# A change to a kernel

A Trainium2 kernel in raw Bass. Each change is traced through the code before it is run; then its result is given, and at the end why.

## The inputs

From the reference program:

~~~python
D_MODEL = 2048
BATCH = 1
SEQ = 256
DEPTH = 1
DEC_BATCH = 8
DEC_SEQ = 16
PAST_LEN = 256
CHUNK = 64
D_POOL = D_MODEL // 4
POOL_WINDOWS = (2, 4, 8, 16)
N_POOL_GROUPS = len(POOL_WINDOWS)
POOL_GROUP = D_POOL // N_POOL_GROUPS
POOL_HIST = max(POOL_WINDOWS) - 1
D_ATTN = D_MODEL - D_POOL
HEAD_DIM = 64
V_DIM = 2 * HEAD_DIM
N_HEADS = D_ATTN // V_DIM
ROT_DIM = HEAD_DIM // 4
ROPE_THETA = 500000.0
Q_BLOCK = 128
D_IN = D_POOL + 3 * D_ATTN
PEER_HEADS = 8
N_KEYS = 128
N_EXPERTS = N_KEYS * N_KEYS
D_KEY = 256
D_HALF = D_KEY // 2
PEER_TOPK = 16
PEER_BLOCK = 128
EPS = 1e-6
kernel_name = "hybrid_pool_diffattn_peer_stream_step"
_drawn_inputs = setup_inputs
def setup_inputs(seed: int = 0) -> dict:
    key = jax.random.key(seed)
    ks = jax.random.split(key, 24)
    f32 = jnp.float32
    nrm = lambda k, shp: jax.random.normal(k, shp, f32)
    return {
        "x_prompt": nrm(ks[0], (BATCH, SEQ, D_MODEL)),
        "x_sample": nrm(ks[1], (DEC_BATCH, DEC_SEQ, D_MODEL)),
        "cache_k": nrm(ks[2], (DEPTH, DEC_BATCH, PAST_LEN, N_HEADS, 2, HEAD_DIM)),
        "cache_v": nrm(ks[3], (DEPTH, DEC_BATCH, PAST_LEN, N_HEADS, V_DIM)),
        "state_pool": nrm(ks[4], (DEPTH, DEC_BATCH, POOL_HIST, D_POOL)),
        "norm1_g": 1.0 + 0.02 * nrm(ks[5], (DEPTH, D_MODEL)),
        "w_in": nrm(ks[6], (DEPTH, D_MODEL, D_IN)) * D_MODEL ** -0.5,
        "w_pool": nrm(ks[7], (DEPTH, N_POOL_GROUPS, POOL_GROUP, POOL_GROUP)) * POOL_GROUP ** -0.5,
        "pool_scale": 1.0 + 0.02 * nrm(ks[8], (DEPTH, D_POOL)),
        "q_norm_g": 1.0 + 0.02 * nrm(ks[9], (DEPTH, HEAD_DIM)),
        "k_norm_g": 1.0 + 0.02 * nrm(ks[10], (DEPTH, HEAD_DIM)),
        "lambda_q1": 0.1 * nrm(ks[11], (DEPTH, HEAD_DIM)),
        "lambda_k1": 0.1 * nrm(ks[12], (DEPTH, HEAD_DIM)),
        "lambda_q2": 0.1 * nrm(ks[13], (DEPTH, HEAD_DIM)),
        "lambda_k2": 0.1 * nrm(ks[14], (DEPTH, HEAD_DIM)),
        "subln_g": 1.0 + 0.02 * nrm(ks[15], (DEPTH, V_DIM)),
        "w_out": nrm(ks[16], (DEPTH, D_MODEL, D_MODEL)) * D_MODEL ** -0.5,
        "norm2_g": 1.0 + 0.02 * nrm(ks[17], (DEPTH, D_MODEL)),
        "w_pq": nrm(ks[18], (DEPTH, D_MODEL, PEER_HEADS * D_KEY)) * D_MODEL ** -0.5,
        "sub_keys": nrm(ks[19], (DEPTH, 2, N_KEYS, D_HALF)) * D_HALF ** -0.5,
        "u_tab": nrm(ks[20], (DEPTH, N_EXPERTS, D_MODEL)) * D_MODEL ** -0.5,
        "v_tab": nrm(ks[21], (DEPTH, N_EXPERTS, D_MODEL)) * PEER_HEADS ** -0.5,
    }
def setup_inputs(seed=0):
    import zlib
    import numpy as np
    out = dict(_drawn_inputs(seed))
    spreads = {}
    factors = {'pool_scale': 50.08, 'q_norm_g': 2.983, 'subln_g': 36.058, 'norm2_g': 19.117}
    for name, (base, spread) in spreads.items():
        noise = np.random.default_rng([zlib.crc32(name.encode()), seed]).standard_normal(out[name].shape)
        drawn = base * np.exp(spread * noise) if base else spread * noise
        out[name] = __import__('jax').numpy.asarray(drawn.astype(out[name].dtype))
    for name, factor in factors.items():
        out[name] = (out[name] * factor).astype(out[name].dtype)
    return out
~~~

## The kernel

This version passes the check below. Parts that the changes do not touch are left out, as marked.

~~~python
import math
from contextlib import ExitStack
import numpy as np
import concourse.bass as bass
from concourse import mybir
P = 128
D = 2048
KC = D // P
SEQ, DEC_B, DEC_S, PAST = 256, 8, 16, 256
NT = (SEQ + DEC_B * DEC_S) // P
T = NT * P
DPOOL, DATT, HEADS, HD, VD = 512, 1536, 12, 64, 128
# ... lines 13 to 19 left out
QS = HD ** -0.5
NEG = -3.0e38
W = 512
KQ = 4
# ... lines 24 to 35 left out
TU = SEQ
# ... lines 37 to 57 left out
C_ID, C_IOTA, C_ROPE, C_PM, C_SM, C_SEL, C_CV, C_INV = 0, 128, 256, 304, 368, 608, 736, 738
C_AD = C_INV + 64
C_END = C_AD + 6
# ... lines 61 to 84 left out
def hybrid_layer(nc, I, O):
# ... lines 86 to 89 left out
    with ctx:
# ... lines 91 to 94 left out
        def at(name, kb, shape, dt=F32):
            return nc.alloc_sbuf_tensor_at(name, shape, dt, offset=base + int(kb * KB))
        xTh = at("xT_hi", 0, [P, KC, T], F32R)
        xTl = at("xT_lo", 24, [P, KC, T], F32R)
# ... lines 99 to 101 left out
        cst = at("cst", 96, [P, C_END])
        m0 = 96 + (C_END * 4) / KB
        prm = at("prm", m0, [P, 512])
        MX, WK = 101.5, 149.5
# ... lines 106 to 114 left out
        ssx = prm[:, 140:143]
        rtx = prm[:, 144:147]
        rrx = prm[:, 148:151]
        ss48 = prm[:, 152:200]
        rt48 = prm[:, 200:248]
        rr48 = prm[:, 248:296]
        so16 = prm[:, 296:312]
        ro16 = prm[:, 312:328]
        rn16 = prm[:, 328:344]
        pst = prm[:, 344:364].rearrange("p (s c) -> p s c", s=2)
        sst = prm[:, 364:370]
# ... lines 126 to 136 stand in the diff
        vc = at("v_cache", WK + 26, [P, 2, 2, GW])
        oall = at("o_all", WK + 34, [P, 16, P])
        sq = at("qk_squares", WK + 42, [P, 6 * GW])
        kTc = at("kT_cache", WK + 42, [P, 2, HG, PAST])
# ... lines 141 to 154 left out
        dT = at("pool_d", 14.25, [P, 4, T])
        ptok = at("pool_tok", 0, [P, NT, W])
        hist = at("pool_hist", WK + 42, [P, W])
        wpl = at("w_pool", WK + 44, [P, 4, P])
        hh = at("h", WK, [P, NT, D])
# ... lines 160 to 166 stand in the diff
        ti = at("top_index", WK + 51, [P, NT, 16, 16], U32)
        tf = at("top_index_f", WK + 54, [P, 16, 16])
        bv = at("best", WK + 55, [P, PH, 16])
        bi = at("best_index", WK + 40, [P, PH, 16], U32)
        bhl = at("best_hl", WK + 40.5, [P, 2, PH, 16], U32)
        bhf = at("best_hl_f", WK + 55.5, [P, 2, PH, 16])
# ... lines 173 to 176 left out
        aout = at("gelu_out", MX + 40, [P, 2, TU])
# ... lines 178 to 192 left out
        bank = [psum[:, i, :] for i in range(8)]
        pS = [psum[:, 1:3, 0:P], psum[:, 1:3, P:3 * P]]
        Gd = nc.dram_tensor("g_dense", (P, P, TD), F32, kind="Internal").ap()
        Ad = nc.dram_tensor("a_dense", (P, P, TU), F32, kind="Internal").ap()
        names = {}
        def sem(n):
            names[n] = ctx.enter_context(nc.semaphore(n))
            return names[n]
        S_const, small_in = sem("s_const"), sem("small_in")
        x_in = [sem(f"x_in{i}") for i in range(NT)]
# ... lines 203 to 210 stand in the diff
        kv_stored = sem("kv_stored")
        sT, sTe = sem("s_T"), sem("s_Te")
        p_tr, p_qkT, p_S, p_mx, p_exp, p_W, p_WT, p_WTe, p_o, p_oe = (sem("p_" + x) for x in "tr qkT S mx exp W WT WTe o oe".split())
        kc_in = [sem("k_cache_in0"), sem("k_cache_in1")]
        vc_in = [sem("v_cache_in0"), sem("v_cache_in1")]
        s_q, s_kt, s_kTe, s_S, s_mx, s_exp, s_M, s_w, s_we, s_o, s_oe = (sem("s_" + x) for x in "q kt kTe S mx exp M w we o oe".split())
        o_sq, o_ss, o_rt, o_n, o_t, o_hi, o_lo = (sem("o_" + x) for x in "sq ss rt n t hi lo".split())
        pl_in, pl_zero, pl_tr, pl_up, pl_d, pl_mm, pl_hi, pl_lo = (sem("pl_" + x) for x in "in zero tr up d mm hi lo".split())
        pool_out = sem("pool_out")
        h_in, h_done = sem("h_in"), sem("h_done")
        key_in, key_tr, key_ev, qT_rdy, qT_ev, sc_rdy, sc_ev = (sem(x) for x in "key_in key_tr key_ev qT_rdy qT_ev sc_rdy sc_ev".split())
        best_rdy, best_exp, rt_ready = (sem(x) for x in "best_rdy best_exp rt_ready".split())
        g_zero, g_scat = sem("g_zeroed"), sem("g_scattered")
        u_in = [sem(f"u_in{i}") for i in range(UR)]
        u_turn, u_hi_done, u_lo_done, u_used, gelu_done = (sem(x) for x in "u_turn u_hi u_lo u_used gelu_done".split())
        a_store = [sem("a_store0"), sem("a_store1")]
        ag_in = [sem("ag_in0"), sem("ag_in1")]
        v_in = [sem(f"v_in{i}") for i in range(VS)]
        row_in = [sem(f"row_in{i}") for i in range(NVB)]
        row_used = sem("row_used")
        urow_in = [sem(f"urow_in{i}") for i in range(NUB)]
        dot_done, dot_gelu = sem("dot_done"), sem("dot_gelu")
        w_mult, wh_done, wl_done, z_done, acc_done, y_done = (sem(x) for x in "w_mult wh_done wl_done z_done acc_done y_done".split())
        y_out = sem("y_out")
        pool_passed = sem("pool_passed")
        ident = cst[:, C_ID:C_ID + P]
# ... lines 237 to 247 left out
        def _(sp):
            def load(n, slot, parts, free):
                sp.wait_ge(free[0], free[1])
                for dst, src in parts:
                    sp.dma_start(dst, src).then_inc(raw_ready[slot], 16)
            def weight_step(n, slot, w, kq, cols):
                load(n, slot, [(raw[:, slot, k * W:(k + 1) * W], w[(kq * KQ + k) * P:(kq * KQ + k + 1) * P, cols])
# ... lines 255 to 260 stand in the diff
                weight_step(BASE_POOL + kq, kq % 2, I["w_in"][0], kq, ds(0, W))
            for nb in range(4):
                for i, kq in enumerate(W_OUT_ORDER):
                    weight_step(nb * 4 + (BASE_WOUT + i), i % 2, I["w_out"][0], kq, slice(nb * W, (nb + 1) * W))
            with sp.Fori(0, 4) as nb:
                for kq in range(4):
                    weight_step(nb * 4 + (BASE_WPQ + kq), kq % 2, I["w_pq"][0], kq, ds(nb * W, W))
            def u_load(m, slot):
                sp.dma_start(rawu[slot], u_v[:, ds(m, 1), :].rearrange("p o d -> p (o d)")).then_inc(u_in[slot], 16)
            def u_next(m, slot):
                sp.wait_ge(u_turn, m * 2 + (2 - 2 * UR))
                u_load(m, slot)
            def store_gelu(m, k):
                sp.wait_ge(gelu_done, m + 3)
                sp.dma_start(Ad[ds(m, 1), :, :].rearrange("o p x -> (o p) x"), aout[:, k, :]).then_inc(a_store[k], 16)
            sp.wait_ge(split_used, BASE_WPQ + 2)
            u_load(2, 2)
            u_load(3, 3)
            for m in range(2):
                sp.wait_ge(lo_done, BASE_U + m + 1)
# ... lines 281 to 299 left out
            sp.wait_ge(dot_done, DOTS)
            sp.wait_ge(g_scat, 16 * N_SCATTER)
            v_routes(0, 0)
            sp.wait_ge(u_turn, 2 * (P - 4) + 2)
            v_weights(2, 2)
            sp.wait_ge(u_turn, 2 * (P - 3) + 2)
# ... lines 306 to 309 left out
            sp.wait_ge(a_store[0], 16 * 64)
            sp.wait_ge(a_store[1], 16 * 64)
            with sp.Fori(1, P // VS) as it:
                for par in range(2):
                    sp.wait_ge(w_mult, it * 2 + (par - 1))
                    v_routes(it * 2 + par, par)
                    for q in range(2):
                        s = 2 * par + q
                        sp.wait_ge(lo_done, it * VS + (s + BASE_V - 1))
                        v_weights(it * VS + s, s)
            sp.wait_ge(row_used, SLOTS)
            sp.dma_start(y_rows[NT - 1], hh[:, NT - 1, :]).then_inc(y_out, 16)
            for t in range(NT - 1):
                for half in range(2):
                    sp.wait_ge(y_done, 4 * t + 2 * half + 2)
                    cols = slice(half * 2 * W, (half + 1) * 2 * W)
                    sp.dma_start(y_rows[t][:, cols], hh[:, t, cols]).then_inc(y_out, 16)
            sp.wait_ge(y_out, 16 * (1 + 2 * (NT - 1)))
            sp.wait_ge(kv_stored, NG * 96)
# ... lines 329 to 334 stand in the diff
            pool.dma_start(subg, I["subln_g"].rearrange("o c -> c o")).then_inc(small_in, 16)
            for m, nme in enumerate(("lambda_q1", "lambda_k1", "lambda_q2", "lambda_k2")):
                pool.dma_start(lin[:, m * HD:(m + 1) * HD], I[nme].broadcast_to([P, HD])).then_inc(small_in, 16)
# ... lines 338 to 344 stand in the diff
                    kv = I["cache_k"][0, b].rearrange("(c p) h m e -> p c (h m e)", p=P)
                    pool.dma_start(kc[:, b % 2, :, :], kv[:, :, ds(g * GW, GW)]).then_inc(kc_in[b % 2], 16)
                k_load(0)
                for b in range(DEC_B):
# ... lines 349 to 354 left out
                    if b == 1:
                        loop_wait(qk_ready, g * 2 + 2)
                        loop_wait(proj_free, g * 9 + (3 + 9))
# ... lines 358 to 366 left out
            pool.wait_ge(proj_free, 3 + 30)
            pool.dma_start(O["pool_prompt"][0, 0], ptok[P - HIST:P, 1, :]).then_inc(pool_out, 16)
            for b in range(DEC_B):
                pool.dma_start(O["pool_sample"][0, b], ptok[16 * b + 1:16 * b + 16, 2, :]).then_inc(pool_out, 16)
# ... lines 371 to 413 left out
            pool.wait_ge(u_used, P)
# ... lines 415 to 417 left out
        def _(act):
            A = nc.scalar.activation
            for one in (p_oe, s_kTe, s_exp, s_we, s_oe):
# ... lines 421 to 459 stand in the diff
            with act.Fori(0, NG) as g:
                def evac_block(blk, tiles=range(NT)):
# ... lines 462 to 468 stand in the diff
                    if s in (4, 8):
                        evac_block(m)
                        act.wait_ge(proj_free, g * 9 + (3 + 3 * m + 3))
                        A(sq[:, m * 3 * GW:(m + 1) * 3 * GW], qk[:, m, :, :].rearrange("p b c -> p (b c)"), ACT.Square).then_inc(q_sq, 1)
                    if s in (5, 9):
                        act.wait_ge(q_ss, g * 2 + (m + 1))
                        A(rt48[:, 24 * m:24 * m + 24], ss48[:, 24 * m:24 * m + 24], ACT.Sqrt, scale=1.0 / HD, bias=epsv).then_inc(q_rt, 1)
                def p_evac(h):
                    act.wait_ge(p_tr, g * 4 + (h + 1))
                    A(qkT[:, h % 2, :], bank[0][:, :], ACT.Copy).then_inc(p_qkT, 1)
                def p_exps(m):
# ... lines 480 to 482 left out
                    for c in range(2):
                        last = A(pP[:, qt, c, 0:nk], pS[qt][:, c, :], ACT.Exp,
                                 scale=QS, bias=pst[:, qt, 2 + c:3 + c], accum_out=pst[:, qt, 4 + c:5 + c])
                    last.then_inc(p_exp, 1)
                def p_wev(m):
                    nkt = m % 2 + 1
                    act.wait_ge(p_WT, g * 8 + (m + 2))
                    A(WTp[:, 0:nkt, :].rearrange("p a b -> p (a b)"), bank[3][:, 0:nkt * P], ACT.Copy).then_inc(p_WTe, 1)
                def p_oev(m):
                    act.wait_ge(p_o, g * 8 + (m + 1))
                    A(oall[:, m, :], bank[3][:, 0:P], ACT.Copy).then_inc(p_oe, 1)
# ... lines 494 to 508 left out
                for b in range(DEC_B):
                    act.wait_ge(s_mx, g * 8 + (b + 1))
                    act.wait_ge(s_w, g * 8 + (b + 1))
                    A(Ps[:, :], bank[6][:, 0:384], ACT.Exp, scale=QS, bias=sst[:, 1:2],
                      accum_out=sst[:, 2:3]).then_inc(s_exp, 1)
# ... lines 514 to 529 left out
                    A(oall[:, 8 + b, :], bank[7][:, 0:P], ACT.Copy).then_inc(s_oe, 1)
                act.wait_ge(s_oe, g * 8 + 9)
                act.wait_ge(p_oe, g * 8 + 9)
                A(sq[:, 0:D], oall[:, :, :].rearrange("p a b -> p (a b)"), ACT.Square).then_inc(o_sq, 1)
                act.wait_ge(o_ss, g + 1)
                A(ro16, so16, ACT.Sqrt, scale=1.0 / VD, bias=epsv).then_inc(o_rt, 1)
                split_hi(g * 12 + 15, 1)
                for i in range(4):
                    act.wait_ge(o_t, g * 4 + (i + 1))
                    if i < 2:
                        A(mixTh[:, ds(g * 4 + (4 + 2 * i), 2), 0:SEQ], bank[3 + i][:, :].rearrange("p (h t) -> p h t", h=2),
                          ACT.Copy, scale=subg).then_inc(o_hi, 1)
# ... lines 542 to 549 left out
            split_hi(BASE_WOUT, 0)
            act.wait_ge(o_lo, 13)
            act.wait_ge(kv_stored, NG * 96)
            act.dma_start(hist[0:DEC_B * HIST, :], I["state_pool"][0].rearrange("b j c -> (b j) c")).then_inc(pl_in, 16)
# ... lines 554 to 560 stand in the diff
            split_hi(BASE_WOUT + 1, 1)
            act.wait_ge(pl_zero, 1)
            for gg in range(4):
                act.wait_ge(pl_tr, gg + 1)
                A(ub[:, gg, 16:272], bank[3 + gg][:, 0:256], ACT.Copy)
                A(ub[:, gg, 272:528].rearrange("p (b s) -> p b s", b=8)[:, :, 16:32],
                  bank[3 + gg][:, 256:384].rearrange("p (b s) -> p b s", b=8), ACT.Copy).then_inc(pl_up, 1)
            act.wait_ge(pl_tr, 5)
            for gg in range(4):
                last = A(ub[:, gg, 272:528].rearrange("p (b s) -> p b s", b=8)[:, :, 1:16],
                         bank[7][:, gg * 120:(gg + 1) * 120].rearrange("p (b s) -> p b s", b=8), ACT.Copy)
            last.then_inc(pl_up, 1)
            split_hi(BASE_WOUT + 2, 0)
            split_hi(BASE_WOUT + 3, 1)
            for gg in range(4):
                act.wait_ge(pl_mm, gg + 1)
# ... lines 577 to 591 stand in the diff
                        act.wait_ge(qT_rdy, nb * 3 + sub + 1)
                    else:
                        act.wait_ge(split_used, BASE_WPQ + nb * 4 + 3 + 3)
# ... lines 595 to 600 stand in the diff
                    score_evac(s // 4 - 1)
            def u_hi(m, k):
                for g in range(2):
                    act.wait_ge(u_turn, 2 * m + g + 1)
                    if m >= 2:
# ... lines 606 to 615 stand in the diff
            for m in range(P):
                if m + 1 < P:
                    u_hi(m + 1, (m + 1) % 2)
                else:
                    act.wait_ge(dot_done, DOTS)
                    A(adot[:, :], adot[:, :], ACT.Gelu_apprx_tanh).then_inc(dot_gelu, 1)
# ... lines 622 to 628 stand in the diff
            def w_hi(j, par):
                act.wait_ge(w_mult, j + 1)
                A(wth[:, par, :, :], wt[:, par, :, :], ACT.Copy).then_inc(wh_done, 1)
# ... lines 632 to 645 left out
        def _(dve):
            V = nc.vector
            def drain():
                dve.drain()
            def refined_rsqrt(r, root, total, tmp, n):
                V.reciprocal(r, root)
                V.tensor_scalar(total, total, 1.0 / n, EPS, ALU.mult, ALU.add)
                drain()
                V.tensor_tensor(tmp, r, r, ALU.mult)
                drain()
                V.tensor_tensor(tmp, tmp, total, ALU.mult)
                drain()
                V.tensor_scalar(tmp, tmp, -0.5, 1.5, ALU.mult, ALU.add)
                drain()
                V.tensor_tensor(r, r, tmp, ALU.mult)
# ... lines 661 to 700 stand in the diff
            V.tensor_tensor(lin[:, 256:384].rearrange("p (m e) -> p m e", m=2), lv[:, :, 0, :], lv[:, :, 1, :], ALU.mult)
            drain()
            V.tensor_reduce(lamin[:, 0:2], lin[:, 256:384].rearrange("p (m e) -> p m e", m=2), AX.X, ALU.add).then_inc(lam_a, 1)
            dve.wait_ge(lam_b, 1)
            V.tensor_tensor(lamv, lame[:, 0:1], lame[:, 1:2], ALU.subtract)
            drain()
            V.tensor_scalar(lamv, lamv, LAM_INIT, None, ALU.add)
            drain()
            V.tensor_scalar(cvt, cst[:, C_CV + 1:C_CV + 2], lamv, None, ALU.mult)
            drain()
            V.tensor_tensor(cvec, cst[:, C_CV:C_CV + 1], cvt, ALU.subtract)
            drain()
            with dve.Fori(0, NG) as g:
                rope = cst[:, C_ROPE:C_PM].rearrange("p (t c e) -> p t c e", t=NT, c=2)
                tmp = sq[:, 0:4 * 192].rearrange("p (k t h e) -> p k t h e", k=4, t=NT, h=8)
                for s in range(SPLIT, 12):
# ... lines 717 to 723 left out
                    elif s in (6, 10):
# ... lines 725 to 728 left out
                        drain()
# ... lines 730 to 827 left out
            src, w = ub, 1
            dsts = [sA, sB, sA, sB]
            for g in range(4):
                lo_c = 2 * w - 1
                V.tensor_tensor(dsts[g][:, g:4, lo_c:UP], src[:, g:4, lo_c:UP], src[:, g:4, lo_c - w:UP - w], ALU.add)
                drain()
                src, w = dsts[g], 2 * w
# ... lines 835 to 837 left out
            for g in range(4):
# ... lines 839 to 846 left out
                drain()
                V.tensor_tensor(dT[:, g, 0:16], dT[:, g, 0:16], ub[:, g, 16:32], ALU.subtract).then_inc(pl_d, 1)
            split_lo(BASE_WOUT + 3, 1)
            for gg in range(4):
                dve.wait_ge(pl_hi, gg + 1)
                V.scalar_tensor_tensor(out=mixTl[:, gg, :], in0=bank[3 + gg][:, 0:T], scalar=pscale[:, gg:gg + 1],
                                       in1=mixTh[:, gg, :].bitcast(F32), op0=ALU.mult, op1=ALU.subtract).then_inc(pl_lo, 1)
            def add_residual(nb, tiles=range(NT)):
                for t in tiles:
                    wait_block(dve, t, 10 + nb, BASE_WOUT + 4 * nb + 3)
                    hs = hh[:, t, nb * W:(nb + 1) * W]
                    V.tensor_tensor(hs, bank[t][:, :], hs, ALU.add).then_inc(h_done, 1)
            dve.wait_ge(h_in, 48)
            for s in range(4, 16):
# ... lines 861 to 867 stand in the diff
                for t in range(NT):
                    for i in range(4 * nb, 4 * nb + 4):
                        k = slice(0, 8) if step < 3 else slice(8, 16)
                        one = scores[:, t, i * P:(i + 1) * P]
                        if step in (0, 3):
                            V.max(tv[:, t, i, k], one)
                        elif step in (1, 4):
                            V.max_index(ti[:, t, i, k], tv[:, t, i, k], one)
                        else:
                            V.match_replace(one, tv[:, t, i, 0:8], one, NEG)
# ... lines 878 to 891 stand in the diff
                                    ringH[:, k, cols].bitcast(F32), ALU.subtract).then_inc(u_lo_done, 1)
            tvh = tv[:, :, :, :].rearrange("p t (h c) k -> p t h c k", c=2)
            tfh = tf[:, :, :].rearrange("p (h c) k -> p h c k", c=2)
# ... lines 895 to 903 left out
            def routing_part(t, j):
# ... lines 905 to 928 left out
                else:
# ... lines 930 to 932 left out
                    drain()
                    V.reciprocal(bst[:, 1, :], bst[:, 0, :])
                    drain()
# ... lines 936 to 943 left out
                    drain()
                    V.tensor_scalar(routeU[:, t:t + 1, 2, :].rearrange("p o x -> p (o x)"), place, cst[:, C_AD + NT + t:C_AD + NT + t + 1],
                                    cst[:, C_AD + t:C_AD + t + 1], ALU.mult, ALU.add).then_inc(rt_ready, 1)
                drain()
            def dot(i):
                dve.wait_ge(urow_in[i % NUB], 16 * (i // NUB + 1))
                row = urow[i % NUB]
                V.tensor_tensor_reduce(row[:, :], row[:, :], xrow[:, :], 1.0, 0.0, ALU.mult, ALU.add, adot[:, i:i + 1]).then_inc(dot_done, 1)
            sweep(3 * N_SWEEPS - 1)
            dots = 0
            for m in range(P):
# ... lines 955 to 957 left out
                if tile_part(m):
                    n, j = tile_part(m)
                    routing_part(TILE_ORDER[n], j)
# ... lines 961 to 966 stand in the diff
            def w_lo(j):
                dve.wait_ge(wh_done, j + 1)
                V.tensor_tensor(wtl[:, j % 2, :, :], wt[:, j % 2, :, :], wth[:, j % 2, :, :].bitcast(F32), ALU.subtract).then_inc(wl_done, 1)
            def add_row(k):
                if k == 0:
                    dve.wait_ge(dot_gelu, 1)
                    V.tensor_tensor(wval[:, :], adot[:, :], route[:, NT - 1, 0, :], ALU.mult)
                    drain()
# ... lines 975 to 978 left out
                V.scalar_tensor_tensor(out=acc, in0=vrow[k % NVB][:, :], scalar=wval[:, k:k + 1], in1=acc,
                                       op0=ALU.mult, op1=ALU.add).then_inc(row_used, 1)
# ... lines 981 to 983 left out
            for m in range(P):
                dve.wait_ge(hi_done, BASE_V + m + 1)
                V.tensor_tensor(vL[m % VS], vraw[m % VS], vH[m % VS].bitcast(F32), ALU.subtract).then_inc(lo_done, 1)
# ... lines 987 to 1000 left out
        def _(pe):
            MM, TR = nc.tensor.matmul, nc.tensor.transpose
            for one in (p_WT, s_S, s_w):
                pe.sem_inc(one, 1)
            pe.sem_inc(split_used, 2)
# ... lines 1006 to 1028 stand in the diff
                if begin:
                    pe.wait_ge(*free(t))
# ... lines 1031 to 1036 stand in the diff
                    last.then_inc(split_used, 1)
                elif end:
                    last.then_inc(proj_ready, 1)
# ... lines 1040 to 1049 stand in the diff
                for s in range(AHEAD, 12):
                    for t in range(NT - 1 if s == 11 else NT):
                        w_in_tile(s, t)
                def p_trans(h):
# ... lines 1054 to 1155 left out
            def w_out_tile(i, t):
                nb, pos = divmod(i, 4)
# ... lines 1158 to 1175 left out
            for gg in range(4):
                pe.wait_ge(pl_d, gg + 1)
                MM(bank[3 + gg][:, 0:T], wpl[:, gg, :], dT[:, gg, :], start=True, stop=True).then_inc(pl_mm, 1)
            w_out_tile(2, 2)
            pe.wait_ge(pl_lo, 4)
# ... lines 1181 to 1194 stand in the diff
                    for sub in range(4):
# ... lines 1196 to 1217 stand in the diff
            def u_turns(n, it, slot, g):
                pe.wait_ge(u_in[slot], it * 16 + 16)
                pe.wait_ge(u_lo_done, n * 2 + (g - 1))
                for i in range(8):
                    b = 8 * g + i
# ... lines 1223 to 1229 stand in the diff
                    if b % 8 == 0:
                        pe.wait_ge(u_lo_done, m * 2 + (b // 8 + 1))
                    c = slice(b * P, (b + 1) * P)
                    k = q % 2
                    last = three(bank[k][:, 0:TU], ringH[:, k, c], ringL[:, k, c], xTh[:, b, 0:TU], xTl[:, b, 0:TU], b == 0, b == KC - 1)
                last.then_inc(u_used, 1)
            pe.wait_ge(sc_ev, 4 * NT)
# ... lines 1237 to 1294 left out
~~~

## The check

Each version is built for the chip and then run in the instruction-level simulator with its race detector on. The run must end, and the outputs must be finite and agree with the reference within bounds. A version can fail by a data race, a semaphore race, a deadlock, NaN or inf, wrong values, a read of memory that it has not written, or a refusal by the build. The simulator fills memory that was never written with NaN and refuses most reads of bytes that still belong to an earlier tile.

## Change 1, to the kernel above

~~~diff
--- before.py
+++ after.py
@@ -126,11 +126,12 @@
         lamin = prm[:, 370:374]
         epsv = prm[:, 374:375]
         nwt = prm[:, 376:424]
+        gT = prm[:, 440:472]
         lin = at("lambda_in", MX + 6, [P, 384])
         xin = at("x_tiles", WK, [P, NT, D])
         gbc = at("norm_gain", WK + 24, [P, D])
         junk = at("squares", WK + 32, [P, D])
-        xs = at("x_normed", WK + 40, [P, 2, D])
+        grow = at("gain_rows", WK + 40, [P, P])
         qk = at("qk", WK, [P, 2, NT, GW])
         vs = at("v_new", WK + 12, [P, NT, GW])
         kc = at("k_cache", WK + 18, [P, 2, 2, GW])
@@ -160,7 +161,10 @@
         scores = at("scores", MX, [P, NT, D])
         qTk = at("qT_keys", WK + 32, [P, 4, T])
         keyT = at("keysT", WK + 38, [P, 2, P])
-        keyr = at("keys_raw", WK + 39, [P, 2, P])
+        keyr = at("keys_raw", WK + 42, [P, 2, P])
+        ones = at("ones", WK + 40, [P, P])
+        diag = at("root_diag", WK + 40.5, [P, 2, P])
+        rootB = at("roots", WK + 56.5, [P, SEQ])
         cand = at("cand", WK + 32, [P, PH, 256])
         eqb = at("eq", WK + 40, [P, PH, TOPK, TOPK])
         tv = at("top_values", WK + 48, [P, NT, 16, 16])
@@ -203,8 +207,9 @@
         g_in1, g_in2 = sem("gain1_in"), sem("gain2_in")
         raw_ready = [sem("raw_ready0"), sem("raw_ready1")]
         hi_done, lo_done, split_used = sem("hi_done"), sem("lo_done"), sem("split_used")
-        n_rt, xs_ready, tr_ready, tr_hi, tr_free = (sem(x) for x in ("n_rt", "xs_ready", "tr_ready", "tr_hi", "tr_free"))
-        n_sq = sem("n_sq")
+        n_sq, n_rt, n_ready, tr_ready, tr_hi, tr_free = (sem(x) for x in "n_sq n_rt n_ready tr_ready tr_hi tr_free".split())
+        gain_turn, gain_ev = sem("gain_turned"), sem("gain_ready")
+        dg_ready, root_bc, root_ev, u_scaled = (sem(x) for x in "dg_ready root_bc root_ev u_scaled".split())
         lam_a, lam_b, lam_c = sem("lam_sums"), sem("lam_exp"), sem("lam_ready")
         proj_ready, proj_free = sem("proj_ready"), sem("proj_free")
         q_sq, q_ss, q_rt, qk_ready = sem("q_sq"), sem("q_ss"), sem("q_rt"), sem("qk_ready")
@@ -255,6 +260,8 @@
                                for k in range(KQ)], (lo_done, n + 1))
             with sp.Fori(0, NG) as g:
                 for s in range(12):
+                    if s == 1:
+                        sp.wait_ge(x_in[NT - 1], 16)
                     blk, kq = divmod(s, 4)
                     weight_step(g * 12 + s, s % 2, I["w_in"][0], kq, ds(g * GW + DPOOL + blk * DATT, W))
             for kq in range(4):
@@ -329,6 +336,9 @@
             sp.wait_ge(pool_out, 16 * 9)
         @block.gpsimd
         def _(pool):
+            xp = [I["x_prompt"][0, 0:P, :], I["x_prompt"][0, P:2 * P, :], I["x_sample"].rearrange("b s d -> (b s) d")]
+            for t in range(NT):
+                pool.dma_start(xin[:, t, :], xp[t]).then_inc(x_in[t], 16)
             for m, nme in enumerate(("q_norm_g", "k_norm_g")):
                 pool.dma_start(gqk[:, m, :], I[nme].broadcast_to([P, HD])).then_inc(small_in, 16)
             pool.dma_start(pscale, I["pool_scale"][0].rearrange("(g c) -> c g", c=P)).then_inc(small_in, 16)
@@ -338,7 +348,8 @@
             def loop_wait(sem, value, signal=pool_passed):
                 pool.wait_ge(sem, value)
                 pool.sem_inc(signal, 1)
-            pool.wait_ge(tr_free, 12)
+            pool.wait_ge(tr_free, KC)
+            pool.wait_ge(n_sq, NT)
             with pool.Fori(0, NG) as g:
                 def k_load(b):
                     loop_wait(s_kt, g * 8 + (b + 1))
@@ -421,39 +432,35 @@
                 act.sem_inc(one, 1)
             act.sem_inc(gelu_done, 2)
             xp = [I["x_prompt"][0, 0:P, :], I["x_prompt"][0, P:2 * P, :], I["x_sample"].rearrange("b s d -> (b s) d")]
-            act.dma_start(xin[:, 0, :], xp[0]).then_inc(x_in[0], 16)
             act.dma_start(cst[:, :], I["cst"]).then_inc(S_const, 16)
-            act.dma_start(gbc[:, :], I["norm1_g"].broadcast_to([P, D])).then_inc(g_in1, 16)
-            for t in range(1, NT):
-                act.dma_start(xin[:, t, :], xp[t]).then_inc(x_in[t], 16)
+            act.dma_start(grow[0:KC, :], I["norm1_g"].rearrange("o (k c) -> (o k) c", c=P)).then_inc(g_in1, 16)
+            act.dma_start(grow[KC:2 * KC, :], I["norm2_g"].rearrange("o (k c) -> (o k) c", c=P)).then_inc(g_in1, 16)
             def split_hi(n, slot, src=None):
                 if src is None:
                     act.wait_ge(raw_ready[slot], n * 32 + (64 - 32 * (slot % 2)))
                 act.wait_ge(split_used, n + 1)
                 A(ringH[:, slot, :], raw[:, slot, :], ACT.Copy).then_inc(hi_done, 1)
-            def norm_part(p, src, ready):
-                def root(t):
-                    act.wait_ge(*ready(t))
-                    A(junk[:, :], src[:, t, :], ACT.Square, accum_out=ssx[:, t:t + 1]).then_inc(n_sq, 1)
-                    act.wait_ge(n_sq, p * 3 + t + 1)
-                    A(rtx[:, t:t + 1], ssx[:, t:t + 1], ACT.Sqrt, scale=1.0 / D, bias=epsv).then_inc(n_rt, 1)
-                def hi(t):
-                    for q in range(4):
-                        n = p * 12 + t * 4 + q
-                        act.wait_ge(tr_ready, n + 1)
-                        A(xTh[:, 4 * q:4 * q + 4, t * P:(t + 1) * P],
-                          bank[3 + q][:, :].rearrange("p (k t) -> p k t", k=4), ACT.Copy).then_inc(tr_hi, 1)
-                root(0)
-                root(1)
-                root(2)
-                hi(0)
-                hi(1)
-                hi(2)
-            act.wait_ge(S_const, 16)
+            def x_hi(p, k):
+                act.wait_ge(tr_ready, p * KC + k + 1)
+                A(xTh[:, k, :], bank[4 + k % 4][:, 0:T], ACT.Copy, scale=gT[:, p * KC + k:p * KC + k + 1]).then_inc(tr_hi, 1)
+            def square(p, t, src):
+                A(junk[:, :], src[:, t, :], ACT.Square, accum_out=ssx[:, t:t + 1]).then_inc(n_sq, 1)
+                act.wait_ge(n_sq, p * NT + t + 1)
+            def roots():
+                A(rtx, ssx, ACT.Sqrt, scale=1.0 / D, bias=epsv).then_inc(n_rt, 1)
             act.wait_ge(z_done, 1)
-            norm_part(0, xin, lambda t: (x_in[t], 16))
+            split_hi(0, 0)
+            act.wait_ge(gain_turn, 1)
+            A(gT, bank[3][:, 0:2 * KC], ACT.Copy).then_inc(gain_ev, 1)
+            act.wait_ge(gain_ev, 1)
             for s in range(SPLIT):
-                split_hi(s, s % 2)
+                if s:
+                    split_hi(s, s % 2)
+                for k in range(4 * s, 4 * s + 4):
+                    x_hi(0, k)
+                if s < NT:
+                    square(0, s, xin)
+            roots()
             act.wait_ge(small_in, 16 * 8)
             act.wait_ge(lam_a, 1)
             A(lame, lamin[:, 0:2], ACT.Exp).then_inc(lam_b, 1)
@@ -462,7 +469,8 @@
                     dst = qk[:, blk, :, :] if blk < 2 else vs[:, :, :]
                     for t in tiles:
                         wait_block(act, t, g * 3 + blk, g * 12 + (4 * blk + 3))
-                        A(dst[:, t, :], bank[t][:, :], ACT.Copy).then_inc(proj_free, 1)
+                        act.wait_ge(n_ready, 1)
+                        A(dst[:, t, :], bank[t][:, :], ACT.Copy, scale=rrx[:, t:t + 1]).then_inc(proj_free, 1)
                 for s in range(SPLIT, 12):
                     split_hi(g * 12 + s, s % 2)
                     m = s // 4 - 1
@@ -554,7 +562,7 @@
             act.dma_start(wpl[:, :, :], I["w_pool"][0].rearrange("g c d -> c g d")).then_inc(pl_in, 16)
             for t in range(NT):
                 wait_block(act, t, 9, BASE_POOL + 3)
-                A(ptok[:, t, :], bank[t][:, :], ACT.Copy).then_inc(proj_free, 1)
+                A(ptok[:, t, :], bank[t][:, :], ACT.Copy, scale=rrx[:, t:t + 1]).then_inc(proj_free, 1)
             for t in range(NT):
                 act.dma_start(hh[:, t, :], xp[t]).then_inc(h_in, 16)
             act.dma_start(gbc[:, :], I["norm2_g"].broadcast_to([P, D])).then_inc(g_in2, 16)
@@ -577,15 +585,15 @@
                 A(mixTh[:, gg, :], bank[3 + gg][:, 0:T], ACT.Copy, scale=pscale[:, gg:gg + 1]).then_inc(pl_hi, 1)
             for s in range(4, 16):
                 split_hi(BASE_WOUT + s, s % 2)
-            act.wait_ge(pool_out, 16 * 9)
-            norm_part(1, hh, lambda t: (h_done, 10 + t))
-            act.dma_start(keyr[:, :, :], I["sub_keys"][0].rearrange("c k d -> k c d")).then_inc(key_in, 16)
-            act.wait_ge(key_tr, 1)
-            A(keyT[:, :, :].rearrange("p c k -> p (c k)"), bank[7][:, 0:256], ACT.Copy).then_inc(key_ev, 1)
+                if s in (6, 10, 14):
+                    act.wait_ge(pool_out, 16 * 9)
+                    for k in range(s - 6, s - 2):
+                        x_hi(1, k)
             def score_evac(nb):
                 for t in range(NT):
                     act.wait_ge(sc_rdy, nb * 3 + t + 1)
-                    A(scores[:, t, nb * W:(nb + 1) * W], bank[4 + t][:, :], ACT.Copy).then_inc(sc_ev, 1)
+                    act.wait_ge(n_ready, 2)
+                    A(scores[:, t, nb * W:(nb + 1) * W], bank[4 + t][:, :], ACT.Copy, scale=rrx[:, t:t + 1]).then_inc(sc_ev, 1)
             def q_evac(nb):
                 for sub in range(4):
                     if sub < 3:
@@ -595,6 +603,22 @@
                     A(qTk[:, sub, :], bank[sub][:, 0:T], ACT.Copy).then_inc(qT_ev, 1)
             for s in range(16):
                 split_hi(BASE_WPQ + s, s % 2)
+                if s == 0:
+                    act.dma_start(keyr[:, :, :], I["sub_keys"][0].rearrange("c k d -> k c d")).then_inc(key_in, 16)
+                    for t in range(NT):
+                        act.wait_ge(h_done, 10 + t)
+                        square(1, t, hh)
+                    roots()
+                if s == 1:
+                    for k in range(12, KC):
+                        x_hi(1, k)
+                if s == 3:
+                    act.wait_ge(key_tr, 1)
+                    A(keyT[:, :, :].rearrange("p c k -> p (c k)"), bank[7][:, 0:256], ACT.Copy).then_inc(key_ev, 1)
+                if s == 4:
+                    act.wait_ge(root_bc, 1)
+                    act.wait_ge(g_zero, 16 * (P // 8))
+                    A(rootB[:, :], bank[7][:, 256:512], ACT.Copy).then_inc(root_ev, 1)
                 if s % 4 == 0 and s:
                     q_evac(s // 4 - 1)
                 if s % 4 == 1 and s > 1:
@@ -606,10 +630,8 @@
                         act.wait_ge(u_used, m - 1)
                     A(ringH[:, k, g * 2 * W:(g + 1) * 2 * W], psum[:, 2 + 2 * g:4 + 2 * g, :], ACT.Copy).then_inc(u_hi_done, 1)
             def gelu(m, k):
-                act.wait_ge(u_used, m + 1)
-                if m >= 2:
-                    act.wait_ge(a_store[k], 16 * (m // 2))
-                A(aout[:, k, :], bank[k][:, 0:TU], ACT.Gelu_apprx_tanh).then_inc(gelu_done, 1)
+                act.wait_ge(u_scaled, m + 3)
+                A(aout[:, k, :], aout[:, k, :], ACT.Gelu_apprx_tanh).then_inc(gelu_done, 1)
             q_evac(3)
             score_evac(3)
             u_hi(0, 0)
@@ -622,7 +644,9 @@
                 if m and tile_part(m - 1) and tile_part(m - 1)[1] == 6:
                     act.wait_ge(best_rdy, tile_part(m - 1)[0] + 1)
                     A(bv[:, :, :], bv[:, :, :], ACT.Exp).then_inc(best_exp, 1)
-                gelu(m, m % 2)
+                if m:
+                    gelu(m - 1, (m - 1) % 2)
+            gelu(P - 1, 1)
             def v_hi(m, s, sets):
                 act.wait_ge(v_in[s], sets * 16 + 16)
                 A(vH[s], vraw[s], ACT.Copy).then_inc(hi_done, 1)
@@ -661,40 +685,27 @@
                 drain()
             dve.sem_inc(o_lo, 1)
             dve.sem_inc(lo_done, 2)
+            dve.sem_inc(u_scaled, 2)
             V.memset(epsv, EPS).then_inc(z_done, 1)
             def split_lo(n, slot):
                 dve.wait_ge(hi_done, n + 1)
                 V.tensor_tensor(ringL[:, slot, :], raw[:, slot, :], ringH[:, slot, :].bitcast(F32), ALU.subtract).then_inc(lo_done, 1)
-            def norm_part(p, src, gain, before=lambda t: None):
-                def scaled(t):
-                    dve.wait_ge(n_rt, p * 3 + t + 1)
-                    refined_rsqrt(rrx[:, t:t + 1], rtx[:, t:t + 1], ssx[:, t:t + 1], nwt[:, 0:1], D)
-                    if t == 0:
-                        dve.wait_ge(*gain)
-                    if t == 2:
-                        dve.wait_ge(tr_ready, p * 12 + 4)
-                    V.scalar_tensor_tensor(out=xs[:, t % 2, :], in0=src[:, t, :], scalar=rrx[:, t:t + 1], in1=gbc[:, :],
-                                           op0=ALU.mult, op1=ALU.mult).then_inc(xs_ready, 1)
-                def lo(t):
-                    for q in range(4):
-                        n = p * 12 + t * 4 + q
-                        dve.wait_ge(tr_hi, n + 1)
-                        V.tensor_tensor(xTl[:, 4 * q:4 * q + 4, t * P:(t + 1) * P],
-                                        bank[3 + q][:, :].rearrange("p (k t) -> p k t", k=4),
-                                        xTh[:, 4 * q:4 * q + 4, t * P:(t + 1) * P].bitcast(F32), ALU.subtract).then_inc(tr_free, 1)
-                before(0)
-                scaled(0)
-                before(1)
-                before(2)
-                scaled(1)
-                lo(0)
-                scaled(2)
-                lo(1)
-                lo(2)
-            norm_part(0, xin, (g_in1, 16))
-            dve.wait_ge(tr_free, 12)
+            def x_lo(p, k):
+                dve.wait_ge(tr_hi, p * KC + k + 1)
+                V.scalar_tensor_tensor(out=xTl[:, k, :], in0=bank[4 + k % 4][:, 0:T], scalar=gT[:, p * KC + k:p * KC + k + 1],
+                                       in1=xTh[:, k, :].bitcast(F32), op0=ALU.mult, op1=ALU.subtract).then_inc(tr_free, 1)
+            def row_roots(p):
+                dve.wait_ge(n_rt, p + 1)
+                refined_rsqrt(rrx, rtx, ssx, nwt[:, 0:NT], D)
+                dve.drain().then_inc(n_ready, 1)
+            split_lo(0, 0)
+            dve.wait_ge(gain_ev, 1)
             for s in range(SPLIT):
-                split_lo(s, s % 2)
+                if s:
+                    split_lo(s, s % 2)
+                for k in range(4 * s, 4 * s + 4):
+                    x_lo(0, k)
+            row_roots(0)
             dve.wait_ge(S_const, 16)
             dve.wait_ge(small_in, 16 * 8)
             lv = lin[:, 0:4 * HD].rearrange("p (m c e) -> p m c e", m=2, c=2)
@@ -861,7 +872,9 @@
                 split_lo(BASE_WOUT + s, s % 2)
                 if s % 4 == 0:
                     add_residual(s // 4 - 1)
-            norm_part(1, hh, (g_in2, 16), lambda t: add_residual(3, (t,)))
+                if s in (6, 10, 14):
+                    for k in range(s - 6, s - 2):
+                        x_lo(1, k)
             def sweep(n):
                 nb, step = divmod(n, N_SWEEPS)
                 dve.wait_ge(sc_ev, 3 * nb + 3)
@@ -878,14 +891,34 @@
                 drain()
             for s in range(16):
                 split_lo(BASE_WPQ + s, s % 2)
+                if s == 0:
+                    add_residual(3)
+                    V.memset(ones[:, :], 1.0)
+                if s == 1:
+                    for k in range(12, KC):
+                        x_lo(1, k)
+                    row_roots(1)
+                    for t in range(2):
+                        last = V.tensor_scalar(diag[:, t, :], ident, rrx[:, t:t + 1], None, ALU.mult)
+                    last.then_inc(dg_ready, 1)
                 if s == 2:
+                    dve.wait_ge(g_in2, 16)
                     V.scalar_tensor_tensor(out=xrow[:, :], in0=hh[:, NT - 1, :], scalar=rrx[:, NT - 1:NT], in1=gbc[:, :],
                                            op0=ALU.mult, op1=ALU.mult)
                     drain()
                 for n in SWEEPS_AT.get(s, ()):
                     sweep(n)
+            def scaled(m, k):
+                dve.wait_ge(u_used, m + 1)
+                if m >= 2:
+                    dve.wait_ge(a_store[k], 16 * (m // 2))
+                if m == 0:
+                    dve.wait_ge(root_ev, 1)
+                V.tensor_tensor(aout[:, k, :], bank[k][:, 0:TU], rootB[:, :], ALU.mult).then_inc(u_scaled, 1)
             def u_lo(m, k):
                 for g in range(2):
+                    if g == 1 and m >= 2:
+                        scaled(m - 2, k)
                     cols = slice(g * 2 * W, (g + 1) * 2 * W)
                     dve.wait_ge(u_hi_done, 2 * m + g + 1)
                     V.tensor_tensor(ringL[:, k, cols], psum[:, 2 + 2 * g:4 + 2 * g, :].rearrange("p b x -> p (b x)"),
@@ -961,6 +994,8 @@
                 while dots < dots_after(m):
                     dot(dots)
                     dots += 1
+            scaled(P - 2, 0)
+            scaled(P - 1, 1)
             def w_product(j):
                 dve.wait_ge(ag_in[j % 2], 32 * (j // 2 + 1))
                 V.tensor_tensor(wt[:, j % 2, :, :], at_[:, j % 2, :, :], gt[:, j % 2, :, :], ALU.mult).then_inc(w_mult, 1)
@@ -1006,23 +1041,19 @@
             pe.sem_inc(s_o, 2)
             pe.sem_inc(s_kt, 2)
             pe.wait_ge(S_const, 16)
-            def norm_part(p):
+            def x_turn(p, k, t):
+                src = xin if p == 0 else hh
+                return TR(bank[4 + k % 4][:, t * P:(t + 1) * P], src[:, t, k * P:(k + 1) * P], ident)
+            def next_turn(p, k):
+                pe.wait_ge(tr_free, p * KC + k - 3)
                 for t in range(NT):
-                    pe.wait_ge(xs_ready, p * 3 + t + 1)
-                    for q in range(4):
-                        n = p * 12 + t * 4 + q
-                        if n >= 4:
-                            pe.wait_ge(tr_free, n - 3)
-                        for i in range(4):
-                            k = 4 * q + i
-                            last = TR(bank[3 + q][:, i * P:(i + 1) * P], xs[:, t % 2, k * P:(k + 1) * P], ident)
-                        last.then_inc(tr_ready, 1)
-                pe.wait_ge(tr_free, p * 12 + 12)
+                    last = x_turn(p, k, t)
+                last.then_inc(tr_ready, 1)
             def three(out, h1, l1, h2, l2, first, last):
                 MM(out, h1, h2, start=first, stop=False)
                 MM(out, h1, l2, start=False, stop=False)
                 return MM(out, l1, h2, start=False, stop=last)
-            def weight_tile(n, slot, kq, t, xh, xl, free, order=(0, 1, 2, 3)):
+            def weight_tile(n, slot, kq, t, xh, xl, free, order=(0, 1, 2, 3), turned=None):
                 if t == 0:
                     pe.wait_ge(lo_done, n + 3)
                 begin, end = kq == order[0], kq == order[3]
@@ -1031,6 +1062,8 @@
                 for k in range(KQ):
                     c = slice(k * W, (k + 1) * W)
                     ts = slice(t * P, (t + 1) * P)
+                    if turned is not None and t == 0:
+                        pe.wait_ge(tr_free, turned + k + 1)
                     last = three(bank[t][:, :], xh[:, kq * KQ + k, ts], xl[:, kq * KQ + k, ts],
                                  ringH[:, slot, c], ringL[:, slot, c], begin and k == 0, end and k == KQ - 1)
                 if t == NT - 1:
@@ -1040,10 +1073,21 @@
             def weight_step(n, slot, kq, xh, xl, free):
                 for t in range(NT):
                     weight_tile(n, slot, kq, t, xh, xl, free)
-            norm_part(0)
+            pe.wait_ge(g_in1, 32)
+            TR(bank[3][:, 0:2 * KC], grow[0:2 * KC, :], cst[0:2 * KC, C_ID:C_ID + 2 * KC]).then_inc(gain_turn, 1)
+            for t in range(NT):
+                pe.wait_ge(x_in[t], 16)
+                for k in range(4):
+                    last = x_turn(0, k, t)
+                    if t == NT - 1:
+                        last.then_inc(tr_ready, 1)
             pe.sem_inc(proj_free, 3)
             for s in range(AHEAD):
-                weight_step(s, s % 2, s, xTh, xTl, lambda t: (proj_free, t + 1))
+                for t in range(NT):
+                    weight_tile(s, s % 2, s, t, xTh, xTl, lambda t: (proj_free, t + 1), turned=4 * s)
+                    for k in range(4 * s + 4 + 2 * t, 4 * s + 6 + 2 * t) if t < 2 else ():
+                        next_turn(0, k)
+            pe.wait_ge(tr_free, KC)
             with pe.Fori(0, NG) as g:
                 def w_in_tile(s, t):
                     weight_tile(g * 12 + s, s % 2, s % 4, t, xTh, xTl, lambda t: (proj_free, g * 9 + (s // 4 * 3 + t + 1)))
@@ -1181,14 +1225,13 @@
             for i in range(3, 16):
                 for t in range(NT):
                     w_out_tile(i, t)
-            norm_part(1)
-            pe.wait_ge(key_in, 16)
-            for c in range(2):
-                last = TR(bank[7][:, c * P:(c + 1) * P], keyr[:, c, :], ident)
-            last.then_inc(key_tr, 1)
-            pe.wait_ge(key_ev, 1)
+                if i in (5, 9, 13):
+                    pe.wait_ge(h_done, (i - 5) // 4 * NT + NT)
+                    for k in range(i - 5, i - 1):
+                        next_turn(1, k)
             def key_scores(nb):
                 pe.wait_ge(qT_ev, nb * 4 + 4)
+                pe.wait_ge(key_ev, 1)
                 if nb:
                     pe.wait_ge(sc_ev, nb * 3)
                 for t in range(NT):
@@ -1196,22 +1239,41 @@
                         last = MM(bank[4 + t][:, sub * P:(sub + 1) * P], qTk[:, sub, t * P:(t + 1) * P], keyT[:, sub % 2, :],
                                   start=True, stop=True)
                     last.then_inc(sc_rdy, 1)
-            pe.wait_ge(h_done, 12)
             for nb in range(4):
                 for kq in range(4):
                     n = BASE_WPQ + nb * 4 + kq
                     pe.wait_ge(lo_done, n + 3)
-                    for sub in range(4):
+                    if nb == 0:
+                        pe.wait_ge(tr_free, KC + KQ * kq + KQ)
+                    subs = (3, 0, 1, 2) if nb == 0 and kq == 0 else (0, 1, 2, 3)
+                    for sub in subs:
                         if kq == 0 and nb:
                             pe.wait_ge(qT_ev, (nb - 1) * 4 + sub + 1)
+                        elif kq == 0 and sub < NT:
+                            pe.wait_ge(h_done, 10 + sub)
                         for k in range(KQ):
                             c = slice(k * W + sub * P, k * W + (sub + 1) * P)
                             last = three(bank[sub][:, 0:T], ringH[:, kq % 2, c], ringL[:, kq % 2, c],
                                          xTh[:, kq * KQ + k, :], xTl[:, kq * KQ + k, :], kq == 0 and k == 0, kq == 3 and k == KQ - 1)
-                        if sub == 3:
+                        if sub == subs[3]:
                             last.then_inc(split_used, 1)
                         elif kq == 3:
                             last.then_inc(qT_rdy, 1)
+                    if nb == 0 and kq == 0:
+                        for k in range(12, KC):
+                            next_turn(1, k)
+                    if nb == 0 and kq == 1:
+                        pe.wait_ge(key_in, 16)
+                        pe.wait_ge(tr_free, 2 * KC)
+                        for c in range(2):
+                            last = TR(bank[7][:, c * P:(c + 1) * P], keyr[:, c, :], ident)
+                        last.then_inc(key_tr, 1)
+                    if nb == 0 and kq == 2:
+                        pe.wait_ge(dg_ready, 1)
+                        pe.wait_ge(key_ev, 1)
+                        for t in range(2):
+                            last = MM(bank[7][:, 256 + t * P:256 + (t + 1) * P], ones[:, :], diag[:, t, :], start=True, stop=True)
+                        last.then_inc(root_bc, 1)
                     if kq == 0 and nb:
                         key_scores(nb - 1)
             key_scores(3)
@@ -1223,7 +1285,7 @@
                     last = TR(bank[2 + b // 4][:, b % 4 * P:(b % 4 + 1) * P], rawu[slot][:, b * P:(b + 1) * P], ident)
                 last.then_inc(u_turn, 1)
             def u_step(m, it, q, turns=True):
-                pe.wait_ge(gelu_done, m + 1)
+                pe.wait_ge(u_scaled, m + 1)
                 for b in range(KC):
                     if turns and b in (2, 8):
                         u_turns(m + 1, it + (q + 1) // UR, (q + 1) % UR, b // 8)
~~~

### Trace

1. Hunks in diff order.
 - Layout: adds `gT` (prm 440:472), `grow`, `ones`, `diag` and `rootB`; moves `keyr` to WK+42; drops `xs`.
 - Semaphores: new gain, root and `u_scaled` names.
 - SP: waits `x_in[NT-1]` at s == 1.
 - Pool: loads x, and waits `tr_free` KC and `n_sq` NT.
 - ACT: `x_hi`, `square`, `roots`; evacuations take `scale=rrx`; the x_hi(1,k) calls are interleaved with w_out (k = 0..11) and w_pq (k = 12..15); the key evacuation moves and a root evacuation is added; gelu runs in place and one trip later.
 - DVE: `x_lo`, `row_roots`, `diag`, `scaled`.
 - PE: gain turn, `next_turn`, key turn, root matmul, `u_scaled` wait.

2. Algebra. The turn carries raw x, `x_hi`/`x_lo` multiply by `gT` per channel, and the row root is applied at evacuation. Partition c of `gT` column p*16+k is gain[k*128+c], because `grow` rows are k for norm1 and 16+k for norm2. The root reaches qk, vs, ptok and scores through `rrx[:, t:t+1]`, where partitions are tokens. In the u product tokens lie on the free axis, so `ones.T @ diag` gives rr[j] in every partition, matching `rootB`. `xrow` still multiplies by root and gain.

3. Start-up. `grow` is filled by two DMAs and PE waits `g_in1` 32. The turn is [32,128] to bank 3 [128,32] with a 32x32 identity, which is legal. ACT waits `gain_turn`, then `gain_ev`, before using `gT`; DVE waits `gain_ev`. Does ACT read `xin` in `square` without `x_in`? x_hi(0,0) waits `tr_ready` 1, which PE raises only after waiting all three `x_in`.

4. First-phase banks. k=0..3 use banks 4..7, and `tr_ready` is raised at t=2. ACT reads, then DVE after `tr_hi`, then `tr_free`. next_turn(0,4) waits `tr_free` 1, and next_turn(0,15) waits 12. No two engines share a bank at once.

5. Do the turns cover k=4..15? Step s gives 4s+4 to 4s+7 for t<2, so AHEAD must be 3; x_hi to k=15 needs SPLIT 4. Both constants are left out. The printed `split_hi(g * 12 + 15, 1)` fits SPLIT 4; AHEAD stays unconfirmed.
   With those values, split_hi(2) needs `split_used` 3, i.e. step 0 done, whose t=2 tile follows turns 4..7 that need only `tr_free` 1..4. split_hi(3) needs step 1. There is no cycle.

6. Overwriting xin. Pool's `kc` at WK+18 overlaps x tile 2; `tr_free` 16 covers PE's turns and `n_sq` 3 covers the squares. ACT's qk evacuation is later on ACT, which has passed tr_ready 16. `oall` covers `grow` (WK+40) and junk, long after their reads.

7. Roots. `square` waits `n_sq` itself, so `roots` sees three finished sums. `refined_rsqrt` runs on width 3 with drains, and `n_ready` sits on a drain, which the Trainium skill's PSUM page names as a true completion point. The second phase overwrites ssx only after ACT has passed `n_ready` 1.

8. Second-phase turns. At i=5 PE waits `h_done` 3 and turns k 0..3 (columns 0..511, residual nb=0). i=9: 6, k 4..7. i=13: 9, k 8..11. ACT at s=6 first does split_hi(6), needing w_out step 4; PE step 5 then needs split_lo(5), already done. DVE's s=4 residual precedes. Step 6 needs split_lo(6), which DVE issues before x_lo. It runs freely.
   Banks 4..6 were pool banks, closed by PE's `pl_lo` 4; bank 7 was evacuated under `pl_up`, and PE's `pl_d` waits follow.

9. Does x_hi(1,0) overwrite `ptok` (offset 0) or `dT`? It waits `pool_out` 144, and ACT passed `pl_mm` for all four groups, so dT was read. DVE's pool sums over `ub` precede pl_d.

10. w_pq start. Order (3,0,1,2): bank 3 is free, and banks 0..2 wait `h_done` 10+sub. The increment moved to `subs[3]`, so `split_used` still rises once, at the end. Then turns 12..15 have `h_done` 12 behind them; next_turn(1,15) waits `tr_free` 28, given by x_lo(1,11). kq=1 needs 24, kq=2 28, kq=3 32.

11. Key and root on bank 7. PE waits `tr_free` 32, turns keys, and ACT evacuates at s=3. split_hi(3) there needs step kq=1, whose increment precedes the key turn. After kq=2 PE waits `key_ev` and `dg_ready`, then writes columns 256:512. The second `start=True` clears bits, not data, as the Trainium skill's PSUM page says, so both halves stay readable. ACT at s=4 needs step 2 used, then `root_bc`; kq=3 needs split_lo(3), already available. ACT's `g_zero` wait guards `rootB`; Pool's zeroing code is left out.

12. Memory here: junk WK+32..40, ones 40..40.5, diag 40.5..41.5, keyr 42..43. hist (42..44) was read before `pl_tr` 5. `eqb` and `bi` later cover ones and diag; the sweeps preceding routing wait `sc_ev`, which ACT gives after `root_bc`. If PH is 8, as the spacing suggests, `bhf` ends at 56.5, exactly where `rootB` starts. Later buffers that might cover `rootB` are unprinted. The space sum needs `base`, also unprinted.

13. u loop counts. `u_scaled` starts at 2. PE u_step(m) waits m+1: scaled(m-2) done, so bank k is free. gelu(m) waits m+3, scaled(m) done. scaled(m) waits a_store[k] 16*(m//2): m=2 needs one store (m=0), m=127 needs 63 on k=1.

14. Can scaled inside u_lo lock the loop? u_lo(m) does g=0, scaled(m-2), g=1. scaled(m-2) needs u_step(m-2), which precedes u_step(m-1), the step that turns m. It also needs store m-4, i.e. gelu(m-4), issued after u_hi(m-2). gelu(m-2) follows u_hi(m) on ACT and needs only scaled(m-2), so no loop on these engines.
   SP is the remaining question: a store of m placed before load m+2 would stall, since gelu(m) now follows u_hi(m+2). Loads 2 and 3 are issued before the loop, and `u_next` waits only for the slot four back; the store placement itself is left out.

15. End. ACT at m=127 waits `dot_done`, and DVE reaches all dots without gelu(126). u_lo(127) contains scaled(125), needing store 123; the old dots needed no later one. scaled(126) and scaled(127) follow, then gelu(126) and gelu(127). The Exp behind `best_exp` comes after u_hi(m+1) at ACT's trip m; DVE waits for it only in a later trip, with its own u_lo(m+1) already done.

16. Operands: PSUM at most one tensor input in x_lo and scaled; all start at partition 0. DMA of x from Pool needs no special form.

17. Weighing: nothing printed fails. The riskiest new access is scaled's write of `aout[k]` against the store of m-2, closed by `dve.wait_ge(a_store[k], 16 * (m // 2))`. Remaining doubt lies in the unprinted SP stores, AHEAD, and `rootB`'s neighbours. The forecast is a pass.

Verdict before the run: it passes the check (chance of passing: 77 in 100).

### Result

The version passed the check.

## Why change 1 passed

A near version failed with a data race:

~~~text
RaceCondition: Single-core race (core 0)
WRITE(squares_61) without proper synchronization with prior op WRITE(keys_raw_91) that updates key_in to 16, but this WRITE only waited on key_in >= 0. The prior op is SDMA packets on HWDGE queue of Activation (qActDynamicHW) engines 0,1,2,3,4,5,6,7,8,9,10,11,12,13,14,15 (#9 on engine 0).
Prior Instruction I-3465 : ACT DMACopy out=[dt.float32@keys_raw_91_set:[[256, 128], [128, 2], [1, 128]]] in=[dt.float32@in_sub_keys_set:[[128, 128], [16384, 2], [1, 128]]] queue=qActDynamicHW mode=Copy oob_is_err=True cce_op=AluOpType.bypass single_packet=False ant_dge_precooked=True  update:S[key_in]+=16
[cut]
~~~

From that version to this one:

~~~diff
--- before.py
+++ after.py
@@ -162,5 +162,5 @@
         qTk = at("qT_keys", WK + 32, [P, 4, T])
         keyT = at("keysT", WK + 38, [P, 2, P])
-        keyr = at("keys_raw", WK + 39, [P, 2, P])
+        keyr = at("keys_raw", WK + 42, [P, 2, P])
         ones = at("ones", WK + 40, [P, P])
         diag = at("root_diag", WK + 40.5, [P, 2, P])
@@ -631,5 +631,5 @@
                     A(ringH[:, k, g * 2 * W:(g + 1) * 2 * W], psum[:, 2 + 2 * g:4 + 2 * g, :], ACT.Copy).then_inc(u_hi_done, 1)
             def gelu(m, k):
-                act.wait_ge(u_scaled, m + 1)
+                act.wait_ge(u_scaled, m + 3)
                 A(aout[:, k, :], aout[:, k, :], ACT.Gelu_apprx_tanh).then_inc(gelu_done, 1)
             q_evac(3)
@@ -645,5 +645,7 @@
                     act.wait_ge(best_rdy, tile_part(m - 1)[0] + 1)
                     A(bv[:, :, :], bv[:, :, :], ACT.Exp).then_inc(best_exp, 1)
-                gelu(m, m % 2)
+                if m:
+                    gelu(m - 1, (m - 1) % 2)
+            gelu(P - 1, 1)
             def v_hi(m, s, sets):
                 act.wait_ge(v_in[s], sets * 16 + 16)
@@ -684,4 +686,5 @@
             dve.sem_inc(o_lo, 1)
             dve.sem_inc(lo_done, 2)
+            dve.sem_inc(u_scaled, 2)
             V.memset(epsv, EPS).then_inc(z_done, 1)
             def split_lo(n, slot):
@@ -1268,4 +1271,5 @@
                     if nb == 0 and kq == 2:
                         pe.wait_ge(dg_ready, 1)
+                        pe.wait_ge(key_ev, 1)
                         for t in range(2):
                             last = MM(bank[7][:, 256 + t * P:256 + (t + 1) * P], ones[:, :], diag[:, t, :], start=True, stop=True)
@@ -1282,5 +1286,5 @@
                 last.then_inc(u_turn, 1)
             def u_step(m, it, q, turns=True):
-                pe.wait_ge(gelu_done, m + 1)
+                pe.wait_ge(u_scaled, m + 1)
                 for b in range(KC):
                     if turns and b in (2, 8):
~~~

The reported race lies in the memory under the key load; the other differing lines order the u loop and bank 7 and do not touch that pair. ACT now issues `act.dma_start(keyr[:, :, :], ...)` at `s == 0` and straight after it runs `square(1, t, hh)`, which writes `junk`. `junk` is 2048 fp32 per partition, 8 KiB, WK+32 to WK+40; `keyr` is 2*128 fp32, 1 KiB.

The near version kept `keyr` at WK+39, so both owned WK+39 to WK+40. Its message names that pair: `WRITE(squares_61)` after `WRITE(keys_raw_91)`, having waited only on `key_in >= 0`. ACT issued both, but issuing a DMA does not complete it; the Trainium skill's DMA page gives the full completion count as the sign that data has landed, and ACT never waits on `key_in`. On a chip the square could likewise overwrite keys (not run).

`keyr = at("keys_raw", WK + 42, [P, 2, P])` removes the overlap: it takes WK+42 to WK+43, clear of `junk`, `ones` and `diag` (ending at WK+41.5). The older tenant `hist` is done: ACT passed `act.wait_ge(pl_tr, 5)` earlier.

In the kernel before the change the two did overlap, but `norm_part(1, ...)` finished every square, each behind an `n_sq` wait, before the load was issued.

The trace in hindsight. The forecast was right. Step 12 decided it: it sets "junk WK+32..40" beside "keyr 42..43", and the recount agrees; it did not remark that the key load is still in flight while the squares run, which is why the gap matters. Step 5 inferred AHEAD 3 and SPLIT 4, and step 14 left the SP store order open; both rested on left-out lines, as did step 11 for Pool's zeroing code and step 12 for the neighbours of `rootB` and the value of PH. The pass settles these for the simulator's check, as it does the space sum.

To carry over. When a change moves a DMA load ahead of compute on the issuing engine, list in bytes every buffer overlapping its destination, and require disjoint bytes, or a wait until the loaded data has been read, for each one that the now-later compute writes.
